# A change to a kernel

A Trainium2 kernel in Tile for eight cores. Each change is traced through the code before it is run; then its result is given, and at the end why.

## The inputs

From the reference program:

~~~python
D_MODEL = 1024
BATCH = 1
SEQ = 256
DEPTH = 2
N_META = 16
N_MIXERS = 2
POOL_WINDOWS = (2, 4, 8, 16)
N_POOL_GROUPS = len(POOL_WINDOWS)
POOL_GROUP = D_MODEL // N_POOL_GROUPS
DIFF_HEAD_DIM = 64
DIFF_HEADS = D_MODEL // (2 * DIFF_HEAD_DIM)
D_FF = 256 * ((8 * D_MODEL // 3 + 255) // 256)
Q_BLOCK = 128
EPS = 1e-6
N_POOL_LAYERS = (DEPTH + 1) // 2
N_ATTN_LAYERS = DEPTH // 2
kernel_name = 'hybrid_pool_diffattn_macaron'
_drawn_inputs = setup_float32
def setup_float32(seed: int = 0) -> dict:
    key = jax.random.key(0)
    ks = jax.random.split(key, 20)
    f32 = jnp.float32
    nrm = lambda k, s, sc: jax.random.normal(k, s, f32) * sc
    gain = lambda k, s: 1.0 + 0.02 * jax.random.normal(k, s, f32)
    NP, NA = N_POOL_LAYERS, N_ATTN_LAYERS
    return {
        'x': jax.random.normal(ks[0], (BATCH, SEQ, D_MODEL), f32),
        'meta_tokens': nrm(ks[1], (N_META, D_MODEL), 1.0),
        'ffn_norm_pre': gain(ks[2], (DEPTH, 2, D_MODEL)),
        'ffn_norm_post': gain(ks[3], (DEPTH, 2, D_MODEL)),
        'ffn_w1': nrm(ks[4], (DEPTH, 2, D_MODEL, D_FF), D_MODEL ** -0.5),
        'ffn_w3': nrm(ks[5], (DEPTH, 2, D_MODEL, D_FF), D_MODEL ** -0.5),
        'ffn_w2': nrm(ks[6], (DEPTH, 2, D_FF, D_MODEL), D_FF ** -0.5),
        'mix_norm_pre': gain(ks[7], (DEPTH, D_MODEL)),
        'mix_norm_post': gain(ks[8], (DEPTH, D_MODEL)),
        'pool_w': nrm(ks[9], (NP, N_POOL_GROUPS, POOL_GROUP, POOL_GROUP), POOL_GROUP ** -0.5),
        'pool_b': nrm(ks[10], (NP, N_POOL_GROUPS, POOL_GROUP), 0.01),
        'pool_scale': 1.0 + 0.1 * jax.random.normal(ks[11], (NP, D_MODEL), f32),
        'attn_w_qkv': nrm(ks[12], (NA, D_MODEL, 3 * D_MODEL), D_MODEL ** -0.5),
        'attn_w_o': nrm(ks[13], (NA, D_MODEL, D_MODEL), D_MODEL ** -0.5),
        'attn_lambda_q1': nrm(ks[14], (NA, DIFF_HEAD_DIM), 0.1),
        'attn_lambda_k1': nrm(ks[15], (NA, DIFF_HEAD_DIM), 0.1),
        'attn_lambda_q2': nrm(ks[16], (NA, DIFF_HEAD_DIM), 0.1),
        'attn_lambda_k2': nrm(ks[17], (NA, DIFF_HEAD_DIM), 0.1),
        'attn_subln': gain(ks[18], (NA, 2 * DIFF_HEAD_DIM)),
    }
def setup_float32(seed=0):
    import zlib
    import numpy as np
    out = dict(_drawn_inputs(seed))
    spreads = {}
    factors = {'ffn_norm_post': 3.119,
     'attn_lambda_q1': 200.0,
     'attn_subln': 200.0,
     'mix_norm_pre': 3.01,
     'mix_norm_post': 3.499}
    for name, (base, spread) in spreads.items():
        noise = np.random.default_rng([zlib.crc32(name.encode()), seed]).standard_normal(out[name].shape)
        drawn = base * np.exp(spread * noise) if base else spread * noise
        out[name] = __import__('jax').numpy.asarray(drawn.astype(out[name].dtype))
    for name, factor in factors.items():
        out[name] = (out[name] * factor).astype(out[name].dtype)
    return out
def setup_inputs():
    return {k: jnp.asarray(v).astype(jnp.bfloat16) for k, v in setup_float32(0).items()}
~~~

## The kernel

This version passes the check below. Parts that the changes do not touch are left out, as marked.

~~~python
import math
import concourse.bass as bass
from concourse import mybir
BF = mybir.dt.bfloat16
FP = mybir.dt.float32
HF = mybir.dt.float16
I32 = mybir.dt.int32
ALU = mybir.AluOpType
ACTF = mybir.ActivationFunctionType
AX = mybir.AxisListType
D = 1024
FF = 352
MT = (128, 128, 96)
EPS = 1e-6
HALO = 15
W_OF = (18, 16)
T0_OF = (0, 144)
LAM_INIT = 0.8 - 0.6 * math.exp(-0.3)
PRE, POST, MPRE, MPOST, PB, PS, SUB = 0, 32, 64, 80, 96, 104, 112
WINS = (2, 4, 8, 16)
PRIO = (
    (0.0, 0.5, 1.0, 0.5, 0.5, 0.0, 0.5, 0.25, 0.5, 1.0),
    (1.0, 0.5, 0.5, 0.5, 1.0, 0.25, 0.5, 0.0, 0.5, 0.25),
)
UVPEN = 0.1
def input_shard_spec():
    c8 = ("core_a", "core_b", "hbm")
    return {
        "ffn_w1": (None, None, None, c8),
        "ffn_w3": (None, None, None, c8),
        "ffn_w2": (None, None, c8, None),
        "attn_w_o": (None, c8, None),
    }
def kernel(tc, ins, outs):
# ... lines 35 to 42 left out
    ) as wrk, tc.psum_pool(name="ps", bufs=2) as ps, tc.tile_pool(
        name="dr", bufs=1, space=bass.MemoryType.DRAM
    ) as dr:
        x0 = wts.tile([128, D], BF, name="x0")
        x1 = wts.tile([128, D], BF, name="x1")
        xm = wts.tile([16, D], BF, name="xm")
        nc.sync.dma_start(out=x0[:], in_=ins["x"][0, 0:128, :])
        vpre = wts.tile([32, 128], BF, name="vpre")
        nc.sync.dma_start(out=vpre[:], in_=ins["ffn_norm_pre"].rearrange("a b (t p) -> (a b t) p", p=128))
        nc.sync.dma_start(out=xm[:], in_=ins["meta_tokens"][:, :])
        W1, W3, W2 = {}, {}, {}
        pending = []
        def load_ffn(i, j):
            w1 = wts.tile([128, 8, FF], BF, name=f"w1_{i}{j}", tag="w1", bufs=3)
            w3 = wts.tile([128, 8, FF], BF, name=f"w3_{i}{j}", tag="w3", bufs=3)
            w2 = wts.tile([128, 3, D], BF, name=f"w2_{i}{j}", tag="w2", bufs=3)
# ... lines 59 to 70 left out
        def pump(after=None, n=1):
            for _ in range(n):
                if not pending:
                    return
                o, i = pending.pop(0)
                d = nc.sync.dma_start(out=o, in_=i)
                if after is not None:
                    tc.add_manual_dep(d.ins, after.ins.name, mybir.DependencyInfo(mybir.DependencyClass.Sync, mybir.DependencyReason.DATA), reason="load pacing")
        load_ffn(0, 0)
        nc.sync.dma_start(out=x1[:], in_=ins["x"][0, 128:256, :])
        pump(n=11)
        pw = wts.tile([128, 8, 256], BF, name="pw")
        for q in range(4):
            pending.append((pw[:, 2 * q : 2 * q + 2, :], ins["pool_w"][0, q].rearrange("(c p) d -> p c d", p=128)))
        load_ffn(0, 1)
        load_ffn(1, 0)
        wqkv = wts.tile([128, 8, 3, 128], BF, name="wqkv")
        pid_s = nc.sync.partition_id()
        sq = ins["attn_w_qkv"][0].rearrange("(k p) f -> p k f", p=128)
        for n in range(3):
            for k in (0, 2, 4, 6):
                pending.append((wqkv[:, k : k + 2, n, :], sq[:, k : k + 2, bass.ds(pid_s * 128 + n * 1024, 128)]))
        wo = wts.tile([128, D], BF, name="wo")
        pending.append((wo[:], ins["attn_w_o"][0]))
        load_ffn(1, 1)
        o1024 = cst.tile([128, 128], BF, name="o1024")
        nc.vector.memset(o1024[:], 1.0 / 1024)
        ones_f = cst.tile([128, 296], FP, name="ones_f")
        nc.vector.memset(ones_f[:], 1.0)
        idf = cst.tile([128, 128], FP, name="idf")
        nc.gpsimd.affine_select(out=idf[:], in_=ones_f[:, 0:128], pattern=[[-1, 128]], compare_op=ALU.is_equal, fill=0.0, base=0, channel_multiplier=1)
        id_h = cst.tile([128, 128], HF, name="id_h")
        nc.vector.tensor_copy(id_h[:], idf[:])
        id_b = cst.tile([128, 128], BF, name="id_b")
        nc.vector.tensor_copy(id_b[:], idf[:])
        band = cst.tile([128, 296], BF, name="band")
        nc.gpsimd.affine_select(out=band[:], in_=ones_f[:], pattern=[[-1, 296]], compare_op=ALU.is_equal, fill=0.0, base=31, channel_multiplier=1)
        o128 = cst.tile([128, 128], BF, name="o128")
        nc.vector.memset(o128[:], 1.0 / 128)
        zer = cst.tile([128, 64], FP, name="zer")
        nc.vector.memset(zer[:], 0.0)
        tri = cst.tile([128, 64], FP, name="tri")
# ... lines 113 to 115 left out
        tri_b = cst.tile([128, 64], BF, name="tri_b")
        nc.vector.tensor_copy(tri_b[:], tri[:])
        stk = cst.tile([128, 64], FP, name="stk")
        nc.vector.tensor_add(stk[:], idf[:, 0:64], idf[:, 64:128])
        iot = cst.tile([128, 144], FP, name="iot")
        nc.gpsimd.iota(iot[:], pattern=[[1, 144]], base=1, channel_multiplier=0, allow_small_or_imprecise_dtypes=True)
        vec = wts.tile([81, 128], BF, name="vec")
        nc.gpsimd.dma_start(out=vec[0:32, :], in_=ins["ffn_norm_post"].rearrange("a b (t p) -> (a b t) p", p=128))
# ... lines 124 to 128 left out
        pbr = wts.tile([128, D], BF, name="pbr")
        nc.gpsimd.memset(pbr[:], 0.0)
        nc.gpsimd.dma_start(out=pbr[0:1, :], in_=ins["pool_b"].rearrange("a g p -> a (g p)"))
        lamv = wts.tile([1, 4, 64], BF, name="lamv")
        for i, nm in enumerate(("q1", "k1", "q2", "k2")):
# ... lines 134 to 136 left out
        SEL = (("am", 0, 0), ("a0", 0, 16), ("b1", 1, 144))
        for nm, g, base in SEL:
            sel[nm] = cst.tile([128, W_OF[g]], BF, name="sel_" + nm)
        cntA = cst.tile([128, 18], FP, name="cntA")
        invA = cst.tile([128, 4, 18], FP, name="invA")
        inv = [cst.tile([128, 8, w], HF, name=f"inv{g}") for g, w in enumerate(W_OF)]
        for i, w in enumerate(WINS):
            nc.gpsimd.memset(inv[1][:, 2 * i : 2 * i + 2, :], 1.0 / w)
        gv = cst.tile([128, 113], FP, name="gv")
        psg = cst.tile([128, 8], FP, name="psg")
        oneb = cst.tile([128, 32], BF, name="oneb")
        nc.vector.memset(oneb[:], 1.0)
        epst = cst.tile([128, 1], FP, name="epst")
        nc.vector.memset(epst[:], EPS)
        def gb(col, w):
            return gv[:, col : col + 8].unsqueeze(2).to_broadcast([128, 8, w])
        sgn = cst.tile([128, 1], FP, name="sgn")
# ... lines 154 to 157 left out
        HOP = {"P": 0.19, "A": 0.14, "D": 0.14}
        XCH = 1.65
        threads = []
        class Thread:
            def __init__(self, gen, prio):
                self.gen, self.prio, self.done, self.value = gen, prio, False, None
                self.req = next(gen)
                threads.append(self)
            def resume(self, v):
                try:
                    self.req = self.gen.send(v)
                except StopIteration as e:
                    self.done, self.value = True, e.value
                    threads.remove(self)
# ... lines 172 to 174 left out
        def release(tag, t, n=1):
            slots[tag] += n
            slot_t[tag] = max(slot_t[tag], t)
        def keep_warm(t):
            t0 = max(free_t["P"], slot_t["F"])
            n = int((t - t0 - 0.15) * 0.85 / 0.066)
            if n < 3 or not slots["F"]:
                return
            wm = ps.tile([128, 128], FP, name="wm", tag="F", bufs=2)
            for _ in range(min(n, 70)):
                nc.tensor.matmul(wm[:], o1024[:], o1024[:], start=True, stop=True)
# ... lines 186 to 211 left out
        def own(g, t):
            w = W_OF[g]
            t = yield ("D", 0.17, t)
            for nm, gg, base in SEL:
                if gg == g:
                    nc.vector.tensor_copy(sel[nm][:], band[:, bass.ds(pid * W_OF[g] + (31 + T0_OF[g] - base), w)])
            yield ("alloc", "F", 1)
            t = yield ("P", 0.5, t)
            hp = ps.tile([128, 8, w], FP, name="hp", tag="F", bufs=2)
            srcs = ((xm, sel["am"], 16), (x0, sel["a0"], 128)) if g == 0 else ((x1, sel["b1"], 128),)
            for n, (xt, st, k) in enumerate(srcs):
                for ft in range(8):
                    nc.tensor.matmul(hp[:, ft, :], xt[0:k, ft * 128 : ft * 128 + 128], st[0:k, :], start=(n == 0 and ft == 0), stop=(n == len(srcs) - 1), skip_group_check=True)
            t = yield ("D", 0.22, t)
            ht = xch.tile([128, 8, w], FP, name=f"h0_{g}")
            nc.vector.tensor_copy(ht[:], hp[:])
            release("F", t)
            h[g] = ht
        def gains(t):
            yield ("alloc", "F", 1)
            t = yield ("P", 0.1, t)
            vps = ps.tile([128, 113], BF, name="vps", tag="F", bufs=2)
            nc.tensor.transpose(vps[:, 0:32], vpre[:], id_b[0:32, 0:32])
            t = yield ("D", 0.15, t)
            nc.vector.tensor_copy(gv[:, 0:32], vps[:, 0:32])
            release("F", t)
            gains_done.done, gains_done.value = True, t
        def gains2(t):
            yield ("alloc", "F", 1)
            t = yield ("P", 0.1, t)
            vps = ps.tile([128, 113], BF, name="vps", tag="F", bufs=2)
            nc.tensor.transpose(vps[:, 0:81], vec[:], id_b[0:81, 0:81])
            t = yield ("D", 0.15, t)
            nc.vector.tensor_copy(gv[:, 32:113], vps[:, 0:81])
            release("F", t)
            t = yield ("D", 0.08, t)
            nc.vector.tensor_scalar(gv[:, 32:64], gv[:, 32:64], 0.5, None, ALU.mult)
            nc.vector.tensor_scalar(gv[:, 112:113], gv[:, 112:113], 1.0 - LAM_INIT, None, ALU.mult)
            t = yield ("D", 0.08, t)
            nc.vector.tensor_mul(psg[:], gv[:, PS : PS + 8], gv[:, MPOST : MPOST + 8])
        def counts(t):
            t = yield ("D", 0.5, t)
            nc.vector.tensor_copy(cntA[:], iot[:, bass.ds(pid * 18, 18)])
            for i, w in enumerate(WINS):
                nc.vector.tensor_scalar(invA[:, i, :], cntA[:], float(w), None, ALU.min)
            t = yield ("D", 0.5, t)
            nc.vector.reciprocal(invA[:], invA[:])
            t = yield ("D", 0.2, t)
            for i in range(4):
                nc.gpsimd.tensor_copy(inv[0][:, 2 * i : 2 * i + 2, :], invA[:, i, :].unsqueeze(1).to_broadcast([128, 2, 18]))
        def lam(t):
            t = yield ("D", 0.2, t)
            lp = cst.tile([1, 2, 64], FP, name="lp")
            nc.vector.tensor_mul(lp[:], lamv[:, 0:3:2, :], lamv[:, 1:4:2, :])
            t = yield ("D", 0.2, t)
            ld = cst.tile([1, 2], FP, name="ld")
            nc.vector.tensor_reduce(ld[:], lp[:], AX.X, ALU.add)
            t = yield ("A", 0.1, t)
            le = cst.tile([1, 2], FP, name="le")
            nc.scalar.activation(le[:], ld[:], ACTF.Exp)
            t = yield ("D", 0.07, t)
            l1 = cst.tile([1, 1], FP, name="l1")
            nc.vector.tensor_sub(l1[:], le[:, 1:2], le[:, 0:1])
            t = yield ("D", 0.07, t)
            nl = cst.tile([1, 1], FP, name="nl")
            nc.vector.tensor_scalar(nl[:], l1[:], -LAM_INIT, None, ALU.add)
            yield ("alloc", "F", 1)
            t = yield ("P", 0.05, t)
            lps = ps.tile([128, 1], FP, name="lps", tag="F", bufs=2)
            nc.tensor.matmul(lps[:], ones_f[0:1, 0:128], nl[:], start=True, stop=True)
            t = yield ("D", 0.07, t)
            nc.vector.tensor_copy(sgn[64:128, :], lps[64:128, :])
            release("F", t)
        hnT = {}
        def first(g, x, t):
            n = 8 * W_OF[g]
            if g not in hnT:
                hnT[g] = xch.tile([128, 8, n], HF, name=f"hn0_{g}")
            o = hnT[g]
            xt, k, off = ((xm, 16, 0), (x0, 128, 16), (x1, 128, 0))[x]
            ss = wrk.tile([128, 1], FP, name="ss", tag=f"ss{x}", bufs=1)
            junk = wrk.tile([128, D], BF, name="junk", tag=f"junk{min(x, 1)}", bufs=1)
            if x == 0:
                t = yield ("D", 1.1, t)
                nc.vector.scalar_tensor_tensor(junk[0:k, :], xt[0:k, :], 1.0, xt[0:k, :], ALU.mult, ALU.mult, accum_out=ss[0:k, :])
            else:
                t = yield ("A", 1.05, t)
                nc.scalar.activation(junk[0:k, :], xt[0:k, :], ACTF.Square, accum_out=ss[0:k, :])
            l = wrk.tile([128, 1], FP, name="rs_l", tag=f"n1l{x}", bufs=1)
# ... lines 301 to 305 left out
            xn = wrk.tile([128, D], HF, name="xn", tag=f"xn{min(x, 1)}", bufs=1)
            nc.vector.tensor_scalar(xn[0:k, :], xt[0:k, :], l[0:k, 0:1], None, ALU.mult)
            if x == 0:
                ta = yield ("alloc", "UV", 1)
                t = yield ("P", 0.25, max(t, ta))
                tp = ps.tile([128, 8, k], HF, name="tp", tag="UV", bufs=3)
                for ft in range(8):
                    nc.tensor.transpose(tp[:, ft, :], xn[0:k, ft * 128 : ft * 128 + 128], id_h[0:k, 0:k])
                tg = yield ("join", gains_done)
                t = yield ("D", 0.2, max(t, tg))
                nc.vector.tensor_mul(o[:, :, off : off + k], tp[:], gb(PRE, k))
                release("UV", t)
                return t
            tps = []
            for f0, f1 in ((0, 5), (5, 8)) if x == 1 else ((0, 8),):
                ta = yield ("alloc", "UV", 1)
                tp = ps.tile([128, 8, k], HF, name="tp", tag="UV", bufs=3)
                tt = yield ("P", (f1 - f0) * 0.07, max(t, ta))
                for ft in range(f0, f1):
                    nc.tensor.transpose(tp[:, ft, :], xn[0:k, ft * 128 : ft * 128 + 128], id_h[0:k, 0:k])
                tps.append((tp, tt))
            tg = yield ("join", gains_done)
            tp, t = tps[0]
            for f0, f1 in ((0, 2), (2, 5)) if x == 1 else ((0, 3), (3, 6), (6, 8)):
                td = yield ("D", 0.07 + 0.133 * (f1 - f0), max(t, tg))
                nc.vector.tensor_mul(o[:, f0:f1, off : off + k], tp[:, f0:f1, :], gv[:, PRE + f0 : PRE + f1].unsqueeze(2).to_broadcast([128, f1 - f0, k]))
            release("UV", td)
            if x == 2:
                return td
            tp, t = tps[1]
            for e in range(5, 8):
                te = yield ("A", 0.25, max(t, tg))
                nc.scalar.activation(o[:, e, off : off + k], tp[:, e, :], ACTF.Copy, scale=gv[:, PRE + e : PRE + e + 1])
            release("UV", te)
            return max(td, te)
        def hn_k(g, kt):
            t = hnT[g]
            if len(t.shape) == 3:
                return t[:, kt, :]
            return t[:, :, kt, :]
        NSEM = 24
        cnt = [0]
        bufs = {}
        shared = []
        for st in range(5):
            for g in range(2):
                w = W_OF[g]
                r = xch.tile([128, 8, 8, w], BF, name=f"a2r_{st}{g}")
                bufs["r", st, g] = r
                shared.append(r[:])
        for st in range(4):
            for g in range(2):
                w = W_OF[g]
                bufs["m", st, g] = xch.tile([128, 8, w], HF, name=f"agm_{st}{g}")
                e = xch.tile([128, 8, 8, w], HF, name=f"age_{st}{g}")
                bufs["e", st, g] = e
                shared.append(e[:])
        for g in range(2):
            w = W_OF[g]
            bufs["pm", g] = xch.tile([128, 8, w], HF, name=f"plm_{g}")
            bufs["pe", g] = xch.tile([128, 9, 8, w], HF, name=f"ple_{g}")
            shared.append(bufs["pe", g][:])
        nc.gpsimd.memset(bufs["pe", 0][:, 0, :, :], 0.0)
        for g in range(2):
            pc, nh = ((72, 2), (128, 1))[g]
            bufs["m", 4, g] = xch.tile([pc, nh, 128], BF, name=f"fim_{g}")
            e = xch.tile([pc, 8, nh, 128], BF, name=f"fie_{g}")
            bufs["e", 4, g] = e
            shared.append(e[:])
        with tc.collective(replica_groups=G8, shared_outs=shared, sems=NSEM) as cc:
            sems = list(cc.sems)
            def a2a(st, g):
                s, r = bufs["s", st, g], bufs["r", st, g]
                sem = sems.pop()
                inc = cc.remote_dma_broadcast_einops(
                    r[:].rearrange("p r t w -> p r (t w)"),
                    s[:].rearrange("p r t w -> p r (t w)"),
                    remote_sem=sem,
                    rearrange="R p S f -> S p R f",
                )
                cc.wait_inc(sem, inc, acquire=[r[:]])
            def ag(st, g):
                m, e = bufs["m", st, g], bufs["e", st, g]
                sem = sems.pop()
                pat = "R p f -> S p R f"
                mi = m[:].rearrange("p t w -> p (t w)")
                eo = e[:].rearrange("p r t w -> p r (t w)")
                inc = cc.remote_dma_broadcast_einops(eo, mi, remote_sem=sem, repeat=pat)
                cc.wait_inc(sem, inc, acquire=[e[:]])
            def down(st, g, mts, lhs, rhs, ncol, joins, t):
                w = W_OF[g]
                ta = yield ("alloc", "O", 3)
                chunks = ((0, 3), (3, 3), (6, 2))
                ops = [ps.tile([128, 3, 160], FP, name="op", tag="O", bufs=3) for _ in chunks]
                nm = len(mts)
                for mi, ksz in enumerate(mts):
                    if joins:
                        t = yield ("join", joins[mi])
                    te = []
                    for ci, (op, (f0, nf)) in enumerate(zip(ops, chunks)):
                        te.append((yield ("P", nf * 0.074, max(t, ta))))
                        for f in range(nf):
                            nc.tensor.matmul(
                                op[:, f, 0:ncol],
                                lhs(mi, f0 + f),
                                rhs(mi),
                                start=(mi == 0 and f == 0),
                                stop=(mi == nm - 1),
                                skip_group_check=True,
                            )
                s = wrk.tile([128, 8, 8, w], BF, name="a2s", tag=f"a2s{g}", bufs=1)
                bufs["s", st, g] = s
                tl = 0.0
                for ci, (op, (f0, nf)) in enumerate(zip(ops, chunks)):
                    cp, e = (nc.vector.tensor_copy, "D") if ci == 1 else (nc.scalar.copy, "A")
                    so = s[:, :, f0 : f0 + nf, :].rearrange("p d f j -> p f d j")
                    t = yield (e, 0.07 + (0.145 if e == "D" else 0.115) * nf, te[ci])
                    cp(so, op[:, 0:nf, 0 : 8 * w].rearrange("p f (d j) -> p f d j", d=8))
                    tl = max(tl, t)
                    release("O", t)
                a2a(st, g)
                return tl + XCH
            def silu(ms, m, up, n, g, vev, hid, t):
                t = yield ("D", 0.22, t)
                c = wrk.tile([128, 144], FP, name="sl_c", tag=f"sl_c{g}", bufs=3)[0:ms, 0:n]
                p = wrk.tile([128, 144], FP, name="sl_p", tag=f"sl_p{g}", bufs=3)[0:ms, 0:n]
                nc.vector.tensor_scalar(c, up[0:ms, 0:n], -42.0, None, ALU.max)
                release("UV", t)
                t = yield ("A", 0.21, t)
# ... lines 435 to 440 left out
                nc.vector.tensor_mul(c, c, p)
                vp, tv = yield ("join", vev)
                t = yield ("D", 0.22, max(t, tv))
                nc.vector.tensor_mul(hid[0:ms, m, 0:n], c, vp[0:ms, 0:n])
                release("UV", t)
                return t
            def ffn(st, g, i, j, t):
                w1, w3, w2 = W1[i, j], W3[i, j], W2[i, j]
                n = 8 * W_OF[g]
                hid = wrk.tile([128, 3, 144], BF, name="hid", tag=f"hid{g}", bufs=1)
                chains = []
                vevs = []
                for x, wt in enumerate((w1, w3)):
                    for m, ms in enumerate(MT):
                        ta = yield ("alloc", "UV", 1)
                        tm = yield ("P", n * 8 / 1950.0, max(t, ta), UVPEN)
                        pt = ps.tile([128, 144], FP, name="uv", tag="UV", bufs=3)
                        for k in range(8):
                            last = nc.tensor.matmul(pt[0:ms, 0:n], wt[:, k, m * 128 : m * 128 + ms], hn_k(g, k), start=(k == 0), stop=(k == 7))
                            if k % 4 == 3:
                                pump(last)
                        if x == 0:
                            vevs.append(Event())
                            chains.append(Thread(silu(ms, m, pt, n, g, vevs[m], hid, tm), mains[g].prio))
                        else:
                            vevs[m].done, vevs[m].value = True, (pt, tm)
                if st == 0:
                    owns[g] = Thread(own(g, tm), 1)
                    if g == 0:
                        Thread(gains2(tm), 1)
                    else:
                        Thread(counts(tm), 1)
                        Thread(lam(tm + 4.0), 2)
                return (
                    yield from down(st, g, MT, lambda mi, ft: w2[0 : MT[mi], mi, ft * 128 : ft * 128 + 128], lambda mi: hid[0 : MT[mi], mi, 0:n], n, chains, 0.0)
                )
            def gather_sum(st, g, ident, t):
                ta = yield ("alloc", "F", 1)
                r = bufs["r", st, g]
                w = W_OF[g]
                t = yield ("P", 0.0041 * 8 * w, max(t, ta))
                F = ps.tile([128, 8, w], FP, name="F", tag="F", bufs=2)
                for s in range(8):
                    nc.tensor.matmul(F[:].rearrange("p t w -> p (t w)"), ident[:], r[:, s, :, :].rearrange("p t w -> p (t w)"), start=(s == 0), stop=(s == 7))
                return F, t
            def ew(w):
                return 0.07 + 8 * w / 960.0
            def square(g, src, w, t):
                t = yield ("A", ew(w), t)
                P = wrk.tile([128, 8, w], BF, name="P", tag=f"P{g}", bufs=1)
                nc.scalar.activation(P[:], src, ACTF.Square)
                return P, t
            def rstd(g, P, w, t):
                ta = yield ("alloc", "F", 1)
                t = yield ("P", 0.2, max(t, ta))
                S = ps.tile([128, w], FP, name="S", tag="F", bufs=2)
                for ft in range(8):
                    nc.tensor.matmul(S[:], o1024[:], P[:, ft, :], start=(ft == 0), stop=(ft == 7))
                l = wrk.tile([128, w], FP, name="rs_l", tag=f"nw{g}l")
                r = wrk.tile([128, w], FP, name="rs_r", tag=f"nw{g}r")
# ... lines 501 to 506 left out
            def update(g, F, Fg_of, hcur, w, t):
                P, tq = yield from square(g, F, w, t)
                tg = yield ("D", ew(w), t)
                Fg = wrk.tile([128, 8, w], FP, name="Fg", tag=f"Fg{g}", bufs=1)
                nc.vector.tensor_mul(Fg[:], *Fg_of)
                release("F", max(tq, tg))
                r1, t = yield from rstd(g, P, w, tq)
                t = yield ("D", ew(w), max(t, tg))
                nc.vector.tensor_mul(Fg[:], Fg[:], r1)
                t = yield ("D", ew(w), t)
                cnt[0] += 1
                hn_ = xch.tile([128, 8, w], FP, name=f"hnew{cnt[0]}")
                nc.vector.tensor_add(hn_[:], Fg[:], hcur)
                return hn_, t
            def norm(g, o, hcur, gpre, w, t):
                P, tq = yield from square(g, hcur, w, t)
                ta = t + 0.5 + 8 * w / 450.0
                a = wrk.tile([128, 8, w], FP, name="apn", tag=f"apn{g}", bufs=1)
                nc.gpsimd.tensor_mul(a[:], hcur, gb(gpre, w))
                r2, t = yield from rstd(g, P, w, tq)
                t = yield ("D", ew(w), max(t, ta))
                nc.vector.tensor_mul(o, a[:], r2)
                return t
            def send_norm(st, g, gpre, t):
                t = yield from norm(g, bufs["m", st, g][:], h[g][:], gpre, W_OF[g], t)
                ag(st, g)
                hnT[g] = bufs["e", st, g]
                return t + XCH
            pool_a = Event()
            def mid_pool(g, t):
                yield ("join", owns[g])
                w = W_OF[g]
                wh = w + HALO
                pm, pe = bufs["pm", g], bufs["pe", g]
                F, t = yield from gather_sum(0, g, id_b, t)
                h1, t = yield from update(g, F[:], (F[:], gb(POST + 0, w)), h[g][:], w, t)
                t = yield from norm(g, pm[:], h1[:], MPRE + 0, w, t)
                sem = sems.pop()
                inc = cc.remote_dma_broadcast_einops(
                    pe[:, 1:9].rearrange("p r t w -> p r (t w)"), pm[:].rearrange("p t w -> p (t w)"), remote_sem=sem, repeat="R p f -> S p R f"
                )
                cc.wait_inc(sem, inc, acquire=[pe[:]])
                to = yield ("D", 0.15, t)
                hp = wrk.tile([128, 8, wh], HF, name="hp_n", tag=f"hp_n{g}", bufs=1)
                nc.vector.tensor_copy(hp[:, :, HALO:], pm[:])
                if g:
                    yield ("join", pool_a)
                t = yield ("D", 0.2, t + XCH)
                nc.vector.tensor_copy(hp[:, :, 0:HALO], pe[:, bass.ds(pid, 1), :, w - HALO : w].rearrange("p o t w -> p (o t) w"))
                if g == 0:
                    nc.gpsimd.tensor_copy(bufs["pe", 1][:, 0, :, 1:16], pe[:, 8, :, w - HALO : w])
                    pool_a.done = True
                a2 = wrk.tile([128, 6, wh - 1], HF, name="pa2", tag="pa2", bufs=1)
                a4 = wrk.tile([128, 4, wh - 3], HF, name="pa4", tag="pa4", bufs=1)
                a8 = wrk.tile([128, 2, wh - 7], HF, name="pa8", tag="pa8", bufs=1)
                sm = wrk.tile([128, 8, w], HF, name="psm", tag="psm", bufs=1)
                df = wrk.tile([128, 8, w], HF, name="df", tag="df", bufs=1)
                t = yield ("D", 0.17, t)
                nc.vector.tensor_add(a2[:], hp[:, 2:8, 1:], hp[:, 2:8, 0 : wh - 1])
                t1 = yield ("D", 0.09, t)
                nc.vector.tensor_add(sm[:, 0:2, :], hp[:, 0:2, HALO:], hp[:, 0:2, HALO - 1 : wh - 1])
                t = yield ("D", 0.13, t)
                nc.vector.tensor_add(a4[:], a2[:, 2:6, 2:], a2[:, 2:6, 0 : wh - 3])
                t1 = yield ("D", 0.09, t1)
                nc.vector.tensor_add(sm[:, 2:4, :], a2[:, 0:2, 14 : 14 + w], a2[:, 0:2, 12 : 12 + w])
                t = yield ("D", 0.1, t)
                nc.vector.tensor_add(a8[:], a4[:, 2:4, 4:], a4[:, 2:4, 0 : wh - 7])
                t1 = yield ("D", 0.09, t1)
                nc.vector.tensor_add(sm[:, 4:6, :], a4[:, 0:2, 12 : 12 + w], a4[:, 0:2, 8 : 8 + w])
                t = yield ("D", 0.09, t)
                nc.vector.tensor_add(sm[:, 6:8, :], a8[:, :, 8 : 8 + w], a8[:, :, 0:w])
                t = yield ("D", 0.15, max(t, t1))
                nc.vector.tensor_mul(sm[:], sm[:], inv[g][:])
                t = yield ("D", 0.15, t)
                nc.vector.tensor_sub(df[:], sm[:], hp[:, :, HALO:])
                ta = yield ("alloc", "F", 1)
                t = yield ("P", 0.75, max(t, ta))
                Y = ps.tile([128, 8, w], FP, name="Y", tag="F", bufs=2)
                for q in range(4):
                    for dt_ in range(2):
                        x = 2 * q + dt_
                        nc.tensor.matmul(Y[:, x, :], pbr[:, x * 128 : x * 128 + 128], oneb[:, 0:w], start=True, stop=False)
                        for ct in range(2):
                            nc.tensor.matmul(Y[:, x, :], pw[:, 2 * q + ct, dt_ * 128 : dt_ * 128 + 128], df[:, 2 * q + ct, :], start=False, stop=(ct == 1))
                t = yield ("D", ew(w), t)
                m = wrk.tile([128, 8, w], FP, name="pm", tag="pm", bufs=1)
                nc.vector.tensor_mul(m[:], Y[:], gb(PS, w))
                h[g], t = yield from update(g, m[:], (Y[:], psg[:].unsqueeze(2).to_broadcast([128, 8, w])), h1[:], w, t)
                return (yield from send_norm(0, g, PRE + 8, t))
            def mid(st, g, ident, gpost, gpre, t):
                F, t = yield from gather_sum(st, g, ident, t)
                h[g], t = yield from update(g, F[:], (F[:], gb(gpost, W_OF[g])), h[g][:], W_OF[g], t)
                return (yield from send_norm(st, g, gpre, t))
            kT = xch.tile([128, 272], HF, name="kT")
            vA = xch.tile([72, 2, 128], BF, name="vA")
            vB = xch.tile([128, 128], BF, name="vB")
            KT = ((0, 72), (72, 72), (144, 128))
            VT = (vA[:, 0, :], vA[:, 1, :], vB[:])
            qz = xch.tile([128, 4, 128], HF, name="qz")
            nc.gpsimd.memset(qz[:], 0.0)
            def attn(g, t):
                st = 3
                w = W_OF[g]
                n = 8 * w
                t0 = T0_OF[g]
                q0 = 16 if g == 0 else 0
                vts = wrk.tile([128, 144], BF, name="vts", tag="vts")
                tx = []
                def project(x):
                    ta = yield ("alloc", "UV", 1)
                    tm = yield ("P", 0.59, max(t, ta))
                    pt = ps.tile([128, 144], FP, name="qkv", tag="UV", bufs=3)
                    for k in range(8):
                        last = nc.tensor.matmul(pt[:, 0:n], wqkv[:, k, x, :], hn_k(g, k), start=(k == 0), stop=(k == 7))
                        if k % 4 == 3:
                            pump(last, 2)
                    if x == 0:
                        for a in (0, 64):
                            te = yield ("A", 0.2, tm)
                            nc.scalar.activation(
                                qz[a : a + 64, 2 * g : 2 * g + 2, a : a + 64],
                                pt[a : a + 64, q0 : q0 + 128].rearrange("p (z q) -> p z q", z=2),
                                ACTF.Copy,
                                scale=0.125,
                            )
                    else:
                        te = yield ("D", 0.22, tm)
                        nc.vector.tensor_copy(kT[:, t0 : t0 + n] if x == 1 else vts[:, 0:n], pt[:, 0:n])
                    release("UV", te)
                    tx.append(te)
                for x in range(2):
                    yield from project(x)
                kvd[g].done = True
                yield ("join", kvd[0])
                def soft(qt, S, t):
                    a0 = t0 + q0 + qt * 64
                    nk = a0 + 64
                    t = yield ("D", 0.07 + nk / 960.0, t)
                    nm = wrk.tile([128, 1], FP, name="nm", tag=f"nm{g}")
                    nc.vector.tensor_reduce(nm[:], S[:, 0:nk], AX.X, ALU.max, negate=True)
                    t = yield ("A", 0.2 + nk / 1400.0, t)
                    E = wrk.tile([128, 272], BF, name="E", tag=f"E{g}")
                    sm = wrk.tile([128, 1], FP, name="sm", tag=f"sm{g}")
                    nc.scalar.activation(E[:, 0:nk], S[:, 0:nk], ACTF.Exp, bias=nm[:], accum_out=sm[:])
                    release("UV", t)
                    t = yield ("D", 0.07, t)
                    rc = wrk.tile([128, 1], FP, name="rc", tag=f"rc{g}")
                    nc.vector.reciprocal(rc[:], sm[:])
                    t = yield ("D", 0.22, t)
                    Dg = wrk.tile([128, 64], BF, name="Dg", tag=f"Dg{g}")
                    nc.vector.tensor_scalar(Dg[:], stk[:], rc[:], sgn[:], ALU.mult, ALU.mult)
                    ta = yield ("alloc", "O", 1)
                    t = yield ("P", 0.15, max(t, ta))
                    aT = ps.tile([128, 3, 64], FP, name="aT", tag="O", bufs=3)
                    kts = [(i, b, min(sz, nk - b)) for i, (b, sz) in enumerate(KT) if b < nk]
                    for i, b, sz in kts:
                        nc.tensor.matmul(aT[0:sz, i, :], E[:, b : b + sz], Dg[:], start=True, stop=True)
                    aS = wrk.tile([128, 3, 64], BF, name="aS", tag=f"aS{g}")
                    tl = t
                    lo = [sz for i, b, sz in kts if i < 2]
                    whole = len(lo) == 2 and lo[0] == lo[1]
                    pieces = [(0, 2, lo[0])] if whole else [(i, i + 1, sz) for i, sz in enumerate(lo)]
                    pieces += [(2, 3, sz) for i, b, sz in kts if i == 2]
                    e, cp = ("A", nc.scalar.copy) if qt else ("D", nc.vector.tensor_copy)
                    for i0, i1, sz in pieces:
                        tl = max(tl, (yield (e, 0.08 + 0.06 * (i1 - i0), t)))
                        cp(aS[0:sz, i0:i1, :], aT[0:sz, i0:i1, :])
                    release("O", tl)
                    return aS, kts, tl
                sts = []
                for qt in range(2):
                    nk = t0 + q0 + qt * 64 + 64
                    ta = yield ("alloc", "UV", 1)
                    ts = yield ("P", 0.15, max(tx[0], tx[1], ta))
                    S = ps.tile([128, 272], FP, name="Sc", tag="UV", bufs=3)
                    nc.tensor.matmul(S[:, 0:nk], qz[:, 2 * g + qt, :], kT[:, 0:nk], start=True, stop=False, skip_group_check=True)
                    nc.tensor.matmul(S[:, nk - 64 : nk], id_b[:], tri_b[:], start=False, stop=True, skip_group_check=True)
                    sts.append(Thread(soft(qt, S, ts), mains[g].prio))
                yield from project(2)
                ta = yield ("alloc", "O", 1)
                t = yield ("P", 0.15, max(tx[2], ta))
                vp = ps.tile([128, 2, 128], BF, name="vp", tag="O", bufs=3)
                if g == 0:
                    for q in range(2):
                        nc.tensor.transpose(vp[0:72, q, :], vts[:, q * 72 : q * 72 + 72], id_b[:])
                else:
                    nc.tensor.transpose(vp[:, 0, :], vts[:, 0:128], id_b[:])
                t = yield ("A", 0.22, t)
                if g == 0:
# ... lines 696 to 698 left out
                release("O", t)
                vvd[g].done = True
                yield ("join", vvd[0])
                ress = []
                for x in sts:
                    ress.append((yield ("join", x)))
                ta = yield ("alloc", "F", 1)
                t = yield ("P", 0.3, max(ta, ress[0][2], ress[1][2]))
                oT = ps.tile([128, 128], FP, name="oT", tag="F", bufs=2)
                for qt, (aS, kts, _) in enumerate(ress):
                    for i, b, sz in kts:
                        nc.tensor.matmul(oT[:, qt * 64 : qt * 64 + 64], VT[i][0:sz, :], aS[0:sz, i, :], start=(i == 0), stop=(i == len(kts) - 1))
                tq = yield ("A", 0.2, t)
                sqo = wrk.tile([128, 128], BF, name="sqo", tag=f"sqo{g}", bufs=1)
                nc.scalar.activation(sqo[:], oT[:], ACTF.Square)
                to = yield ("D", 0.26, t)
                og = wrk.tile([128, 128], FP, name="og", tag=f"og{g}", bufs=1)
                nc.vector.tensor_scalar(og[:], oT[:], gv[:, SUB : SUB + 1], None, ALU.mult)
                release("F", max(tq, to))
                ta = yield ("alloc", "F", 1)
                t = yield ("P", 0.08, max(tq, ta))
                So = ps.tile([128, 128], FP, name="So", tag="F", bufs=2)
                nc.tensor.matmul(So[:], o128[:], sqo[:], start=True, stop=True)
                l = wrk.tile([128, 128], FP, name="ro_l", tag=f"ro_l{g}", bufs=1)
                t = yield ("A", 0.2, t)
# ... lines 724 to 728 left out
                oN = wrk.tile([128, 144], BF, name="oN", tag=f"oN{g}", bufs=1)
# ... lines 730 to 732 left out
                return (
                    yield from down(3, g, (128,), lambda mi, ft: wo[:, ft * 128 : ft * 128 + 128], lambda mi: oN[:, 0:n], n, None, t)
                )
            kvd = (Event(), Event())
            vvd = (Event(), Event())
            def final(g, t):
                w = W_OF[g]
                F, t = yield from gather_sum(4, g, id_b, t)
                hh, t = yield from update(g, F[:], (F[:], gb(POST + 24, w)), h[g][:], w, t)
                t = yield ("D", 0.2, t)
                hb = wrk.tile([128, w, 8], BF, name="hb", tag="hb")
                nc.vector.tensor_copy(hb[:].rearrange("p w t -> p t w"), hh[:])
                m, e = bufs["m", 4, g], bufs["e", 4, g]
                pc, nh = ((72, 2), (128, 1))[g]
                ta = yield ("alloc", "UV", 1)
                t = yield ("P", 0.15, max(t, ta))
                tp = ps.tile([128, 2, 128], BF, name="ftp", tag="UV", bufs=3)
                for q in range(nh):
                    nc.tensor.transpose(tp[0:pc, q, :], hb[:].rearrange("p w t -> p (w t)")[:, q * pc : q * pc + pc], id_b[:])
                t = yield ("D", 0.2, t)
                nc.vector.tensor_copy(m[:], tp[0:pc, 0:nh, :])
                release("UV", t)
                ag(4, g)
                if g == 0:
                    nc.sync.dma_start(
                        out=out[0, 2:128, :].rearrange("(x j) (t f) -> (j t) x f", j=9, t=8),
                        in_=e[:, 1:8].rearrange("p r q f -> p (r q) f"),
                    )
                    nc.sync.dma_start(out=out[0, 0:2, :].rearrange("j (t f) -> (j t) f", t=8), in_=e[56:72, 0, 1, :])
                else:
                    nc.sync.dma_start(out=out[0, 128:256, :].rearrange("(r j) (t f) -> (j t) r f", r=8, t=8), in_=e[:, :, 0, :])
            def group(g, t):
                steps = (
                    lambda t: ffn(0, g, 0, 0, t),
                    lambda t: mid_pool(g, t),
                    lambda t: ffn(1, g, 0, 1, t),
                    lambda t: mid(1, g, id_b, POST + 8, PRE + 16, t),
                    lambda t: ffn(2, g, 1, 0, t),
                    lambda t: mid(2, g, id_b, POST + 16, MPRE + 8, t),
                    lambda t: attn(g, t),
                    lambda t: mid(3, g, id_b, MPOST + 8, PRE + 24, t),
                    lambda t: ffn(4, g, 1, 1, t),
                    lambda t: final(g, t),
                )
                for step, prio in zip(steps, PRIO[g]):
                    if mains:
                        mains[g].prio = prio
                    t = yield from step(t)
            def main(g, xs, prio):
                ths = [Thread(first(g, x, tx), prio + 0.2 * (x == 0)) for x, tx in xs]
                t = 0.0
                for th in ths:
                    t = max(t, (yield ("join", th)))
                yield from group(g, t)
            ET = mybir.EngineType
            with tc.manual_schedule(engines={ET.PE, ET.Activation, ET.DVE}):
                free_t.update(P=0.5, A=1.6, D=2.6)
                owns, mains = {}, {}
                mains[0] = Thread(main(0, ((1, 2.75), (0, 2.75)), 0), 0)
                Thread(gains(5.0), 0)
                mains[1] = Thread(main(1, ((2, 3.7),), 0.5), 0.5)
                run()
~~~

## The check

Each version is built for the chip and then run in the instruction-level simulator with its race detector on. The run must end, and the outputs must be finite and agree with the reference within bounds. A version can fail by a data race, a semaphore race, a deadlock, NaN or inf, wrong values, a read of memory that it has not written, or a refusal by the build. The simulator fills memory that was never written with NaN and refuses most reads of bytes that still belong to an earlier tile. Tile gives a tile its slot at its first write; tiles of one tag take their slots in the order in which the code first writes them, while other ready work may be reordered; a deadlock over slots is found when the kernel is built.

## Change 1, to the kernel above

~~~diff
--- before.py
+++ after.py
@@ -19,8 +19,8 @@
 PRE, POST, MPRE, MPOST, PB, PS, SUB = 0, 32, 64, 80, 96, 104, 112
 WINS = (2, 4, 8, 16)
 PRIO = (
-    (0.0, 0.5, 1.0, 0.5, 0.5, 0.0, 0.5, 0.25, 0.5, 1.0),
-    (1.0, 0.5, 0.5, 0.5, 1.0, 0.25, 0.5, 0.0, 0.5, 0.25),
+    (0.0, 0.0, 1.0, 0.0, 0.25, 0.5, 0.5, 0.5, 1.0, 0.5),
+    (1.0, 0.0, 1.0, 0.0, 1.5, 0.25, 0.25, 0.25, 0.0, 0.25),
 )
 UVPEN = 0.1
 def input_shard_spec():
@@ -367,7 +367,7 @@
             shared.append(bufs["pe", g][:])
         nc.gpsimd.memset(bufs["pe", 0][:, 0, :, :], 0.0)
         for g in range(2):
-            pc, nh = ((72, 2), (128, 1))[g]
+            pc, nh = 4 * W_OF[g], 2
             bufs["m", 4, g] = xch.tile([pc, nh, 128], BF, name=f"fim_{g}")
             e = xch.tile([pc, 8, nh, 128], BF, name=f"fie_{g}")
             bufs["e", 4, g] = e
@@ -549,6 +549,22 @@
                 to = yield ("D", 0.15, t)
                 hp = wrk.tile([128, 8, wh], HF, name="hp_n", tag=f"hp_n{g}", bufs=1)
                 nc.vector.tensor_copy(hp[:, :, HALO:], pm[:])
+                tn = yield ("D", 0.12, t)
+                nh = wrk.tile([128, 8, w], HF, name="nh", tag=f"nh{g}", bufs=1)
+                nc.vector.tensor_scalar(nh[:], pm[:], -1.0, None, ALU.mult)
+                ta = yield ("alloc", "F", 1)
+                ta = yield ("P", 0.75, max(tn, ta))
+                Y = ps.tile([128, 8, w], FP, name="Y", tag="F", bufs=2)
+                for x in range(8):
+                    nc.tensor.matmul(Y[:, x, :], pbr[:, x * 128 : x * 128 + 128], oneb[:, 0:w], start=(x == 0), stop=False, skip_group_check=True)
+                def mix(src, stop):
+                    for q in range(4):
+                        for dt_ in range(2):
+                            for ct in range(2):
+                                nc.tensor.matmul(
+                                    Y[:, 2 * q + dt_, :], pw[:, 2 * q + ct, dt_ * 128 : dt_ * 128 + 128], src[:, 2 * q + ct, :], start=False, stop=stop and ct == 1, skip_group_check=True
+                                )
+                mix(nh, False)
                 if g:
                     yield ("join", pool_a)
                 t = yield ("D", 0.2, t + XCH)
@@ -576,18 +592,9 @@
                 t = yield ("D", 0.09, t)
                 nc.vector.tensor_add(sm[:, 6:8, :], a8[:, :, 8 : 8 + w], a8[:, :, 0:w])
                 t = yield ("D", 0.15, max(t, t1))
-                nc.vector.tensor_mul(sm[:], sm[:], inv[g][:])
-                t = yield ("D", 0.15, t)
-                nc.vector.tensor_sub(df[:], sm[:], hp[:, :, HALO:])
-                ta = yield ("alloc", "F", 1)
-                t = yield ("P", 0.75, max(t, ta))
-                Y = ps.tile([128, 8, w], FP, name="Y", tag="F", bufs=2)
-                for q in range(4):
-                    for dt_ in range(2):
-                        x = 2 * q + dt_
-                        nc.tensor.matmul(Y[:, x, :], pbr[:, x * 128 : x * 128 + 128], oneb[:, 0:w], start=True, stop=False)
-                        for ct in range(2):
-                            nc.tensor.matmul(Y[:, x, :], pw[:, 2 * q + ct, dt_ * 128 : dt_ * 128 + 128], df[:, 2 * q + ct, :], start=False, stop=(ct == 1))
+                nc.vector.tensor_mul(df[:], sm[:], inv[g][:])
+                t = yield ("P", 0.5, max(t, ta))
+                mix(df, True)
                 t = yield ("D", ew(w), t)
                 m = wrk.tile([128, 8, w], FP, name="pm", tag="pm", bufs=1)
                 nc.vector.tensor_mul(m[:], Y[:], gb(PS, w))
@@ -740,27 +747,30 @@
                 F, t = yield from gather_sum(4, g, id_b, t)
                 hh, t = yield from update(g, F[:], (F[:], gb(POST + 24, w)), h[g][:], w, t)
                 t = yield ("D", 0.2, t)
-                hb = wrk.tile([128, w, 8], BF, name="hb", tag="hb")
-                nc.vector.tensor_copy(hb[:].rearrange("p w t -> p t w"), hh[:])
+                hb = wrk.tile([128, 2, w, 4], BF, name="hb", tag="hb")
+                nc.vector.tensor_copy(hb[:].rearrange("p x w q -> p w q x"), hh[:].rearrange("p (q x) w -> p w q x", x=2))
                 m, e = bufs["m", 4, g], bufs["e", 4, g]
-                pc, nh = ((72, 2), (128, 1))[g]
+                pc = 4 * w
                 ta = yield ("alloc", "UV", 1)
                 t = yield ("P", 0.15, max(t, ta))
                 tp = ps.tile([128, 2, 128], BF, name="ftp", tag="UV", bufs=3)
-                for q in range(nh):
-                    nc.tensor.transpose(tp[0:pc, q, :], hb[:].rearrange("p w t -> p (w t)")[:, q * pc : q * pc + pc], id_b[:])
-                t = yield ("D", 0.2, t)
-                nc.vector.tensor_copy(m[:], tp[0:pc, 0:nh, :])
+                for x in range(2):
+                    nc.tensor.transpose(tp[0:pc, x, :], hb[:, x, :, :].rearrange("p w q -> p (w q)"), id_b[:])
+                t = yield ("D", 0.34, t)
+                nc.vector.tensor_copy(m[:], tp[0:pc, :, :])
                 release("UV", t)
                 ag(4, g)
                 if g == 0:
                     nc.sync.dma_start(
-                        out=out[0, 2:128, :].rearrange("(x j) (t f) -> (j t) x f", j=9, t=8),
-                        in_=e[:, 1:8].rearrange("p r q f -> p (r q) f"),
+                        out=out[0, 2:128, :].rearrange("(r j) (q f) -> (j q) r f", r=7, q=4),
+                        in_=e[:, 1:8].rearrange("p r x f -> p r (x f)"),
                     )
-                    nc.sync.dma_start(out=out[0, 0:2, :].rearrange("j (t f) -> (j t) f", t=8), in_=e[56:72, 0, 1, :])
+                    nc.scalar.dma_start(out=out[0, 0:2, :].rearrange("j (q f) -> (j q) f", q=4), in_=e[64:72, 0].rearrange("p x f -> p (x f)"))
                 else:
-                    nc.sync.dma_start(out=out[0, 128:256, :].rearrange("(r j) (t f) -> (j t) r f", r=8, t=8), in_=e[:, :, 0, :])
+                    nc.sync.dma_start(
+                        out=out[0, 128:256, :].rearrange("(r j) (q f) -> (j q) r f", r=8, q=4),
+                        in_=e[:].rearrange("p r x f -> p r (x f)"),
+                    )
             def group(g, t):
                 steps = (
                     lambda t: ffn(0, g, 0, 0, t),
~~~

### Trace

1. The hunks in order.
   - PRIO: scheduling priorities of the two groups, per step. No buffer is touched.
   - `pc, nh = 4 * W_OF[g], 2`: shapes of `fim_g` and `fie_g`. For g=0 this is 72, 2 as before. For g=1 it becomes 64, 2 instead of 128, 1.
   - mid_pool, first part: new tile `nh` (tag `nh{g}`, HF), early alloc of an F slot, Y written by bias matmuls and by `mix(nh, False)` before the halo arrives.
   - mid_pool, second part: `df = sm * inv`, `mix(df, True)`. The old sub, alloc and Y block are removed.
   - final: `hb` becomes [128, 2, w, 4], the transposes run over x, there is one copy to `m`, and the three output DMAs get new patterns. One of them moves to `nc.scalar`.

2. Algebra of the pool change. Before: Y = b + W(sm·inv − hp[HALO:]), and hp[:, :, HALO:] is a copy of pm. After: Y = b + W(−pm) + W(sm·inv). These are equal. Rounding: sm·inv is held in fp16 rather than the difference, and each product goes into fp32 PSUM. The relative fp16 error of about 5e-4 on values of normal size is small beside bf16 weights. The old code also rounded sm·inv to fp16 before the subtraction. Values agree.

3. PSUM flags on Y. Y is [128, 8, w] FP: 8·18·4 = 576 bytes for g=0 and 512 for g=1, both inside one 2 KiB bank. The bias loop uses `start=(x == 0)`. At x=0, start clears the has_written bits over the whole bank on all four quadrants and writes columns 0..w-1. At x=1..7, start=False finds clear bits and overwrites. Then `mix(nh, False)` accumulates on set bits for all 8 x, and `mix(df, True)` does the same. The Trainium skill's PSUM page gives exactly this idiom: first_mm only on the first matmul in the bank, later columns overwriting. The matmuls need PE program order, and manual_schedule includes PE, so they stay as written. The old code used start=True per x with its group completed before the next, so both forms are sound. Does the simulator object to groups left open? `skip_group_check=True` is passed on each new matmul, as own() does for the same pattern.

4. Could another tile share Y's bank while Y is open? Two live tiles never share a bank. Y has one of the F tag's two slots. keep_warm's `wm` takes an F tile, but only when `slots["F"]` is nonzero. Its own slot accounting sits in part in left-out lines.

5. F slots and deadlock. Y is now held from before the halo wait until `release("F", ...)` inside update. Where is Y released? `update(g, m[:], (Y[:], ...))` does `release("F", max(tq, tg))` after the Fg multiply, which reads Y. m, the other reader of Y, is produced earlier on DVE. This is unchanged.
   - In update, P comes from m and Fg from Y, the slot is released, and then rstd allocates one F. So the thread holds none when it asks again.
   - In the new mid_pool the sequence is: gather_sum alloc F, update releases it, rstd alloc (released in rstd's left-out lines), norm's rstd likewise, then Y alloc and hold.
   - Between the Y alloc and its release the thread waits on `yield ("join", pool_a)` if g is 1. No F alloc lies between.
   
   Can group 1 hold Y while waiting on pool_a, and group 0 then starve for F? Group 1 holds 1 of 2, leaving 1. Group 0 needs one at a time (gather, rstd, rstd, Y), so it can proceed to set `pool_a.done`. The gains2, lam and own threads take one F each and release it without needing anything held by the pool. Both groups holding Y at once uses both slots. Group 0's Y needs only DVE and PE work before its release, while other threads wait for F but do not block it. No cycle arises in the trace-time scheduler.

6. Real slot order in Tile. Tiles of a tag are first written in code order, which is the order the threads are resumed in. Suppose group 1's Y is first written (bias matmul), then group 0's gather F, S, S and Y are emitted. A release frees a tile's slot only after its readers. With two slots and Y1 open, the later F tiles must take the other slot.
   - Can the hardware order deadlock? All PE, ACT and DVE instructions follow the trace order on their engine, and for its data every instruction waits on earlier instructions in that order. A tile whose slot is reused at its alloc had its last reader emitted before `release`, so waits point backwards.
   - If slots rotate strictly, tile n would need tile n−2 released, and Y1 could be that tile while still open. In the changed code a long-held Y with two or more further F tiles traced meanwhile would then need Y's slot. The language text says slots are allocated from a free pool, not rotated, so the free one is chosen. own's hp and lam's lps are allocations interleaved under the same counting.

7. GpSimd is outside manual_schedule's engine set. `nc.gpsimd.tensor_copy(bufs["pe", 1][:, 0, :, 1:16], pe[:, 8, ...])` is untouched. The new DVE ops read pm, which the norm multiply on DVE wrote, and Tile tracks that dependency. pm is only read by the broadcast, so reads meet reads.

8. Variable name collisions. In mid_pool, `nh` is a new local. `ta` is set from alloc and then from the P yield, and is used in `max(t, ta)` for the second P. `Y` and `mix` are defined before use, and `mix` closes over Y and pw. `t` is not rebound in mix. `df` is allocated with tag `df`, bufs=1, and its write now comes from the `tensor_mul` into df. `sm` is still written in full: 0:2, 2:4, 4:6, 6:8.

9. `df` and `sm` have bufs=1 and are shared across groups. Group 1's df write must wait for group 0's `mix(df)`, which is earlier in trace order unless the two interleave. Could group 1's tile be first-written before group 0's last read is emitted? Group 1 joins pool_a, which group 0 sets just before allocating a2. The chain a2, a4, a8, sm, df of each group could then interleave: group 1's `a2` write after group 0's `a2` write but before group 0's reads of a2 are emitted.
   - That would make a forward-pointing wait on DVE's fixed order: group 1's a2 write on DVE needs group 0's later DVE read, which is a deadlock. The passing code has this hazard and avoids it by timing, as group 0 runs ahead. The change alters both PRIO and timing, so it needs testing.
   - `pool_a.done = True` is set in group 0 when its halo copy is emitted. Group 1, if waiting, then asks `("D", 0.2, t + XCH)` with its own t. Group 0 asks `("D", 0.17, t)`. The mid_pool entries of PRIO are now 0.0 for both groups, against 0.5 and 0.5 before: equal in each version.
   - Group 1's start time must lie within about 1.2 µs of group 0's chain for trouble. Group 1's FFN 0 follows group 0's by its own P time (6·0.53 ≈ 3.2 µs plus down), and its t includes its own XCH. The old chain from halo to last df read was about 1.2 + 0.75 µs. The new one drops the sub and lowers the P to 0.5, so it is shorter.
   - The selection in `run` is left out, so this rests on time estimates: group 1 about 3 µs behind. PRIO of ffn0 is (0.0, 1.0) unchanged, so group 0 keeps its lead.

10. SBUF growth. `nh0` is 8·18·2 = 288 bytes, `nh1` 256. fim_1 and fie_1 go from 256 and 2048 bytes to 512 and 4096 per partition. hb is the same size. Total is about +2.8 KiB. The total cannot be formed because pool lines are left out. Estimate of the large parts: w1 and w3 3·5632·2 = 33 KiB, w2 18 KiB, wqkv 6, pw 4, a2r 5·(2304+2048) ≈ 21, age 4·4352 ≈ 17, a2s 4, others tens of KiB. That is well below 208 KiB.

11. final's transpose. `hb` [p, x, w, q] gets `hb.rearrange("p x w q -> p w q x")` from `hh.rearrange("p (q x) w -> p w q x", x=2)`, so tile t = 2q+x. Shapes: [128, w, 4, 2] both sides, 4 dims with partition. Each side has three free dims: hb strides 4, 1, 4w; hh strides 1, 2w, w. It is a legal 4-D operand. The transpose of hb[:, x] as (w q) has 72 or 64 columns and gives tp[0:4w, x, 128] with partition j·4+q, BF in and BF out. The tile is 2·128·2 = 512 bytes, the output count is 128 with unit step and 4-byte start. `m[:]` is [pc, 2, 128] and `tp[0:pc, :, :]` matches. All of tp's read bytes are written.

12. ag(4, g): m as "p (t w)" gives [pc, 256], e as "p r (t w)" [pc, 8, 256]. For g=0 these shapes equal the passing ones. For g=1 there are 64 partitions instead of 128. Can the broadcast take 64 partitions? The g=0 call already passes with 72, so 128 is not required there, and 64 is a rounder number. The wait value `inc` is what the call returns.

13. Output DMAs. Element feature = t·128+p = q·256 + x·128 + f, so (q f256) with f256 = (x f). Out "(r j) (q f) -> (j q) r f" with q=4 has f=256.
   - g=0: r=7, j=18, 7·18 = 126 rows, 2..127. Core r holds tokens 18r..18r+17 of 144 (16 meta first), so core 1 starts at token 18, x row 2. e[:, 1:8] is [72, 7, 256]. Match.
   - Rows 0:2 are core 0, tokens 16 and 17, partitions 16·4=64..71: `e[64:72, 0]`. Match, [8, 256].
   - g=1: 8·16 = 128 rows, [64, 8, 256]. Match.
   - (j q) merges on the DRAM side: j stride 1024, q stride 256, 4·256 = 1024, so a uniform step.
   
   `nc.scalar.dma_start` is issued from Activation, an HWDGE queue, and Activation is a manually scheduled engine. Its wait on e (acquire) holds ACT in order until the group 0 gather ends. Group 1's final work on ACT emitted later then waits for a remote write from peers. Every core sends group 0's m before issuing that DMA and the send depends only on earlier work, so no cross-core cycle forms: each peer's group 0 send comes from earlier positions in its own queues.

14. ACT blocked behind g=0's gather: is the triggering of `ag` tied to ACT? The a2a and ag sends are issued through cc and Tile. The ACT wait needs only remote g=0 sends, whose inputs precede it.

15. Semaphore count: 5 a2a + 5 ag per group would use at most 24 as before. The calls per group are unchanged: a2a at 0, 1, 2, 3, 4; ag at 0–4 less none; pool 1. That makes 11 per group, 22 in all.

16. Weighing. The algebra, accumulation flags, layout and output indexing all close. The riskiest new access is `mix(df, True)` into the long-open Y bank, opened by `start=(x == 0)` and released in update after the Fg multiply. The remaining risk is a slot-order deadlock from the altered PRIO, resting on the left-out `run`. The forecast is a pass.

Verdict before the run: it passes the check (chance of passing: 77 in 100).

### Result

The version read memory that it had not written, or went out of bounds.

~~~text
concourse.bass_interp.WorkerFailure: Worker process crashed during simulation: 1 (exit code 1), 2 (exit code 1), 3 (exit code 1), 4 (exit code 1), 5 (exit code 1), 6 (exit code 1), 7 (exit code 1)
Worker 1 raised RuntimeError: Attempt to read data for sbuf tensor inv0_199 (id: 45) accessed memory that's uninitialized
(The other workers' errors are in this exception's `raised`, and on stderr.)
~~~

## Trying a fix

Worker 1 read `inv0`, tile `inv[0]`, before any write. Workers 1 to 7 crashed; only worker 1's error is printed. `inv[0]` is written by the last copies of `counts`, a priority-1 thread started only at the end of group 1's up-projections. Group 0 reads it in `nc.vector.tensor_mul(df[:], sm[:], inv[g][:])`, and no join links the two. The read was therefore likely emitted first, without a dependency to wait on. The new `PRIO` lowers group 0's `mid_pool` from 0.5 to 0.0, likely the trigger; the selection in `run` is left out. The repair must order emission. A join after `mix(nh, False)` keeps the early mixing and precedes `pool_a.done`, so group 0 does not stall while sharing `sm` and `df`. `gains2` and `lam` have the same unguarded form.

~~~diff
--- before.py
+++ after.py
@@ -250,4 +250,5 @@
             t = yield ("D", 0.08, t)
             nc.vector.tensor_mul(psg[:], gv[:, PS : PS + 8], gv[:, MPOST : MPOST + 8])
+            gains2_done.done = True
         def counts(t):
             t = yield ("D", 0.5, t)
@@ -260,4 +261,5 @@
             for i in range(4):
                 nc.gpsimd.tensor_copy(inv[0][:, 2 * i : 2 * i + 2, :], invA[:, i, :].unsqueeze(1).to_broadcast([128, 2, 18]))
+            inv_done.done = True
         def lam(t):
             t = yield ("D", 0.2, t)
@@ -282,4 +284,5 @@
             t = yield ("D", 0.07, t)
             nc.vector.tensor_copy(sgn[64:128, :], lps[64:128, :])
+            lam_done.done = True
             release("F", t)
         hnT = {}
@@ -534,6 +537,10 @@
                 return t + XCH
             pool_a = Event()
+            inv_done = Event()
+            gains2_done = Event()
+            lam_done = Event()
             def mid_pool(g, t):
                 yield ("join", owns[g])
+                yield ("join", gains2_done)
                 w = W_OF[g]
                 wh = w + HALO
@@ -566,4 +573,5 @@
                                 )
                 mix(nh, False)
+                yield ("join", inv_done)
                 if g:
                     yield ("join", pool_a)
@@ -646,4 +654,5 @@
                 kvd[g].done = True
                 yield ("join", kvd[0])
+                yield ("join", lam_done)
                 def soft(qt, S, t):
                     a0 = t0 + q0 + qt * 64
~~~

Every reader of `inv`, `psg`, the later columns of `gv` and `sgn` is now emitted after its writer, so Tile sees each dependency. No memory is added. While group 0 waits it holds one F slot for `Y`; the other serves `own` and `lam`, and `counts` needs none, so no cycle should form. The main risks are an altered interleaving over single-buffer pool tiles and a second fault in the new output path that the crash hid. Chance of passing: 82 in 100.

The patched version passed the check.

The run confirms that ordering emission by joins removes the crash; the patched version was not run on a chip. It cures the fault and keeps the new `PRIO`, the early `mix(nh, False)` and the output layout. It gives up some scheduling freedom: group 0's halo copy and adds now also follow `counts`, though only the multiply by `inv[0]` reads it. The `gains2_done` and `lam_done` joins were not tested alone. The single-buffer pool tiles shared by both groups still rely on time estimates.

## Why change 1 failed

The rule that decides the case is that a read is ordered only behind writes already emitted: where none has been, Tile gives the read no write to wait for. It comes from the code and the message. Before the change nothing but the priorities and time estimates protected these lines.

The dropped `sub` and the old alloc both stood after the multiply by `inv`, so dropping the one and moving the other up could not themselves bring it forward. The early mixing on PE could still delay group 1's up-projections, and with them the start of `counts`. The new `PRIO` alone was not run, and the selection in `run` is left out, so the share of each is not shown.

A chip would be harmed: nothing makes the DVE read follow the Pool write, so it could scale the pool sums by stale SBUF contents. The Trainium skill's architecture page adds that engines run in parallel unless a semaphore orders them.

The trace in hindsight. No step visited `inv[0]`. Step 2 used `inv` only as algebra, and step 8 checked `Y`, `mix`, `df` and `sm` but not the other operand of the rewritten `tensor_mul(df[:], sm[:], inv[g][:])`. The printed `Thread(counts(tm), 1)`, whose handle is not kept, showed that no reader could join it. Step 9 treated the altered `PRIO` solely as a slot hazard, and its estimate that group 1 runs about 3 µs behind pointed at the fault, since `counts` starts from group 1.

Step 5 says that group 0's `Y` needs only DVE and PE work before its release, which is false: `update` first asks for Activation in `square`, and only then reaches `release("F", max(tq, tg))`. This did not cause the failure. Step 6's claim that every instruction waits only on earlier ones is no safety for a missing writer. Step 16 named a slot-order deadlock as the remaining risk of the altered `PRIO`: what struck was a read with no write emitted before it. The patched version passed with the output layout, the early `Y` and the altered `PRIO` in place, so the conclusions of steps 2, 3, 11, 12 and 13 hold. Step 15's count holds: per group there are five `a2a`, five `ag` sends and one pool send, so eleven, and 22 of the 24 semaphores are used.

To carry over. When a change alters the priorities or timing of generator threads that emit a Tile program, list each tile filled by a thread that is started and not joined, and check that every reader joins that thread, or an event that it sets after the write, before reading, either itself or through an earlier join that it follows.
